# A change to a kernel

A Trainium2 kernel in Tile. Each change is traced through the code before it is run; then its result is given, and at the end why.

## The inputs

From the reference program:

~~~python
D_MODEL = 1024
BATCH = 1
SEQ = 256
DEPTH = 2
HEAD_DIM = 64
ROT_DIM = HEAD_DIM // 4
ROPE_THETA = 500000.0
NORM_EPS = 1e-6
NEG_INF = -1e30
MOBA_HEADS = 8
MOBA_BLOCK = 256
MOBA_TOPK = 3
MOBA_Q_CHUNK = 32
NSA_HEADS = 8
NSA_KV_HEADS = 2
NSA_GROUP = NSA_HEADS // NSA_KV_HEADS
NSA_CMP_LEN = 32
NSA_CMP_STRIDE = 16
NSA_CMP_HIDDEN = 256
NSA_SEL_BLOCK = 64
NSA_SEL_TOPK = 16
NSA_WINDOW = 512
NSA_Q_CHUNK = 32
NSA_FORCE = 1e4
DIFF_HEADS = 8
DIFF_QK_DIM = HEAD_DIM
DIFF_V_DIM = 2 * HEAD_DIM
DIFF_Q_CHUNK = 128
FFN_HIDDEN = -(-8 * D_MODEL // (3 * 256)) * 256
MOBA_W = MOBA_HEADS * HEAD_DIM
NSA_Q_W = NSA_HEADS * HEAD_DIM
NSA_KV_W = 3 * 2 * NSA_KV_HEADS * HEAD_DIM
NSA_GATE_W = 3 * NSA_HEADS
SPARSE_IN = 3 * MOBA_W + NSA_Q_W + NSA_KV_W + NSA_GATE_W
SPARSE_SPLITS = [MOBA_W, 2 * MOBA_W, 3 * MOBA_W, 3 * MOBA_W + NSA_Q_W, 3 * MOBA_W + NSA_Q_W + NSA_KV_W]
SPARSE_OUT = MOBA_W + NSA_Q_W
DIFF_OUT = DIFF_HEADS * DIFF_V_DIM
~~~

The reference program's inputs, by name, type and shape:

~~~text
x: float32 [1, 256, 1024]
c: float32 [1, 1024]
positions: int32 [1, 256]
ada_w: float32 [2, 1024, 6144]
ada_b: float32 [2, 6144]
attn_norm: float32 [2, 1024]
ffn_norm: float32 [2, 1024]
ffn_w_gate: float32 [2, 1024, 2816]
ffn_w_up: float32 [2, 1024, 2816]
ffn_w_down: float32 [2, 2816, 1024]
sp_w_in: float32 [1, 1024, 2840]
sp_w_out: float32 [1, 1024, 1024]
moba_q_norm: float32 [1, 64]
moba_k_norm: float32 [1, 64]
nsa_q_norm: float32 [1, 64]
nsa_k_norm: float32 [1, 3, 64]
nsa_cmp_pos: float32 [1, 2, 32, 64]
nsa_cmp_w1: float32 [1, 2, 32, 64, 256]
nsa_cmp_w2: float32 [1, 2, 256, 64]
diff_w_in: float32 [1, 1024, 3072]
diff_w_out: float32 [1, 1024, 1024]
diff_q_norm: float32 [1, 64]
diff_k_norm: float32 [1, 64]
diff_lambda: float32 [1, 4, 64]
diff_out_norm: float32 [1, 128]
~~~

## The kernel

This version passes the check below. Parts that the changes do not touch are left out, as marked.

~~~python
import math
from contextlib import ExitStack
import numpy as np
import concourse.bass as bass
import concourse.tile as tile
from concourse import bass_isa, mybir
from concourse._compat import with_exitstack
F32 = mybir.dt.float32
F32R = mybir.dt.float32r
I32 = mybir.dt.int32
AF = mybir.ActivationFunctionType
ALU = mybir.AluOpType
AX = mybir.AxisListType
P = 128
S = 256
D = 1024
FF = 2816
NT = S // P
KD = D // P
NEG = -1e30
EPS = 1e-6
RC = 0.703952253
RD = 1.68191391
RSEED = 520226633.0
TWO_PI = 2.0 * math.pi
C1 = 6.28125
C2 = float(np.float32(TWO_PI - C1))
C3 = float(np.float32(TWO_PI - C1 - C2))
RND = 12582912.0
INPLACE = False
NQ = 2
def weave(*gens):
    live = [[g, n, 0] for g, n in gens]
    while live:
        live.sort(key=lambda e: (e[2] + 0.5) / e[1])
        e = live[0]
        try:
            next(e[0])
            e[2] += 1
        except StopIteration:
            live.remove(e)
def drain(g):
    for _ in g:
        pass
@with_exitstack
def tile_trunk(ctx: ExitStack, tc: tile.TileContext, x, c, positions, ada_w, ada_b, attn_norm, ffn_norm,
               ffn_w_gate, ffn_w_up, ffn_w_down, sp_w_in, sp_w_out, moba_q_norm, moba_k_norm, nsa_q_norm,
               nsa_k_norm, nsa_cmp_pos, nsa_cmp_w1, nsa_cmp_w2, diff_w_in, diff_w_out, diff_q_norm,
               diff_k_norm, diff_lambda, diff_out_norm, out):
    nc = tc.nc
    V, A, T, G = nc.vector, nc.scalar, nc.tensor, nc.gpsimd
    cp = ctx.enter_context(tc.tile_pool(name="cp", bufs=1))
    wp = ctx.enter_context(tc.tile_pool(name="wp", bufs=1))
    sp = ctx.enter_context(tc.tile_pool(name="sp", bufs=1))
    pp = ctx.enter_context(tc.tile_pool(name="pp", bufs=1, space=bass.MemoryType.PSUM))
    bank_tiles = [pp.tile([P, 512], F32, name=f"bank{i}") for i in range(8)]
    bank_at = {}
    def bank(*group):
        i = bank_at.get(group, 0)
        bank_at[group] = i + 1
        return bank_tiles[group[i % len(group)]]
    ACC, SC, TR, OT, CB = [], [], [], [], []
    PT = []
    def banks(acc, sc, tr, ot, cb=(), pt=()):
        ACC[:], SC[:], TR[:], OT[:], CB[:], PT[:] = acc, sc, tr, ot, cb, pt
    banks([0, 1, 2], [4, 5], [6, 7], [3], [3])
    FACC = (0, 1, 2, 3)
    FGU = (4, 5, 6, 7)
    uid = [0]
    def nm(s):
        uid[0] += 1
        return f"{s}{uid[0]}"
    def tmp(shape, tag, bufs, dt=F32):
        return sp.tile(shape, dt, name=nm(tag), tag=tag, bufs=bufs)
    dma = nc.sync.dma_start
    def gdma(*a):
        return tc.keep_in_program_order(nc.gpsimd.dma_start(*a))
    closed = {}
    chain = []
    def mm(o, lhsT, rhs, start, stop):
        ins = T.matmul(o, lhsT=lhsT, rhs=rhs, start=start, stop=stop).ins
        key = o.tensor.name
        if start and key in closed:
            tc.add_manual_dep(ins, closed[key], mybir.DependencyInfo(mybir.DependencyClass.NoSync,
                                                                    mybir.DependencyReason.DATA))
        if stop:
            closed[key] = ins.name
        if chain:
            if chain[0]:
                tc.add_manual_dep(ins, chain[0], mybir.DependencyInfo(mybir.DependencyClass.NoSync,
                                                                     mybir.DependencyReason.DATA))
            chain[0] = ins.name
        return ins
    cs_raw = cp.tile([P, 8], F32, name="cs_raw")
    xs = cp.tile([P, NT, D], F32, name="xs")
    ident = cp.tile([P, P], F32, name="ident")
    ones = cp.tile([P, P], F32, name="ones")
    G.memset(ones, 1.0)
    tc.keep_in_program_order(G.affine_select(out=ident, in_=ones, pattern=[[1, P]], compare_op=ALU.is_equal, fill=0.0,
                                             base=0, channel_multiplier=-1))
    bias = cp.tile([P, D], F32, name="bias")
    cth = cp.tile([P, 8], F32, name="cth")
    cs = cp.tile([P, 8], F32, name="cs")
    dma(cs_raw, c[0].rearrange("(p t) -> p t", t=8))
    A.activation(out=cth, in_=cs_raw, func=AF.Tanh, scale=0.5)
    V.scalar_tensor_tensor(out=cs, in0=cth, scalar=1.0, in1=cs_raw, op0=ALU.add, op1=ALU.mult)
    V.tensor_scalar(out=cs, in0=cs, scalar1=0.5, scalar2=None, op0=ALU.mult)
    def rsqrt(src, n, eps, sign=1.0, eng=None):
        w = tmp([P, 16], "rs_w", 4)[:, 0:n]
        y = tmp([P, 16], "rs_y", 6)[:, 0:n]
        a = tmp([P, 16], "rs_a", 4)[:, 0:n]
        b = tmp([P, 16], "rs_b", 4)[:, 0:n]
        E = eng or (V if n == 1 else G)
        def scalar(o, i, m, c_):
            E.tensor_scalar(out=o, in0=i, scalar1=m, scalar2=c_, op0=ALU.mult, op1=ALU.add)
        def mul(o, i0, i1):
            E.tensor_tensor(out=o, in0=i0, in1=i1, op=ALU.mult)
        def add_mul(o, i, c_, j):
            if E is V:
                V.scalar_tensor_tensor(out=o, in0=i, scalar=c_, in1=j, op0=ALU.add, op1=ALU.mult)
            else:
                G.tensor_scalar(out=i, in0=i, scalar1=c_, scalar2=None, op0=ALU.add)
                mul(o, i, j)
        def yyw():
            if n == 1:
                V.scalar_tensor_tensor(out=a, in0=y, scalar=w, in1=y, op0=ALU.mult, op1=ALU.mult)
            else:
                mul(a, y, y)
                mul(a, a, w)
        scalar(w, src, -RC, -RC * eps)
        scalar(y.bitcast(I32), w.bitcast(I32), -0.5, RSEED)
        yyw()
        add_mul(y, a, RD, y)
        yyw()
        scalar(b, a, sign * 0.375 / (RC * RC), sign * 1.25 / RC)
        mul(b, b, a)
        add_mul(y, b, sign * 1.875, y)
        return y
    def split(src, hi, lo):
        i1 = A.activation(out=hi, in_=src, func=AF.Copy)
        i2 = V.tensor_tensor(out=lo, in0=src, in1=hi.bitcast(F32), op=ALU.subtract)
        return i1, i2
    hold = []
    anc = []
    def after(i, j):
        tc.add_manual_dep(i.ins, j.ins.name, mybir.DependencyInfo(mybir.DependencyClass.NoSync,
                                                                 mybir.DependencyReason.DATA))
    def raw_tile():
        return wp.tile([P, 1024], F32, name=nm("raw"), tag="raw", bufs=3)
    FIRST = [("nkv", 2), ("nkv", 2), ("tok4", 2), ("tok4", 2), ("qTm", 1), ("kTm", 1), ("vm", 1), ("kTn", 1),
             ("mod", 2), ("mod", 2), ("qT", 1), ("ada_acc", 2), ("araw", 2), ("araw", 2), None]
    def first_raw():
        if not FIRST:
            return raw_tile()
        at = FIRST.pop(0)
        if at is None:
            return bias
        if at[0] == "araw":
            return wp.tile([P, 1024], F32, name=nm("araw"), tag="araw", bufs=2)
        return tmp([P, 1024], *at)
    R6 = ("ring",) * 6
    units = dict(first=[], cyc=list(R6), n=0)
    def plan(first, cyc):
        units.update(first=list(first), cyc=list(cyc), n=0)
    def unit_tiles():
        if units["first"]:
            at = units["first"].pop(0)
        else:
            at = units["cyc"][units["n"] % len(units["cyc"])]
            units["n"] += 1
        if at == "ring":
            n = units["r"] = (units.get("r", -1) + 1) % 6
            return [(wp, f"{g}{n}", 1) for g in ("hi", "lo")]
        n = dict(araw=2, nkv=2, tok4=2, ada_acc=2)
        return [(wp if g == "araw" else sp, g, n.get(g, 1)) for g in (at if type(at) is tuple else (at, at))]
    def wunit(src, k, n):
        ht, lt = unit_tiles()
        m = k * n
        hi = ht[0].tile([P, 1024], F32R, name=nm(ht[1]), tag=ht[1], bufs=ht[2])
        once = INPLACE and lt[2] == 1
        raw = lt[0].tile([P, 1024], F32, name=nm(lt[1]), tag=lt[1], bufs=1) if once else raw_tile()
        dma(raw[:, 0:m].rearrange("p (k n) -> p k n", k=k), src)
        lo = lt[0].tile([P, 1024], F32R, name=nm(lt[1]), tag=lt[1], bufs=lt[2])
        i1, i2 = split(raw[:, 0:m], hi[:, 0:m], lo[:, 0:m])
        if hold:
            h = hold.pop(0)
            if h:
                after(i1, h[1])
                after(i2, h[0])
        return (hi[:, 0:m].rearrange("p (k n) -> p k n", k=k), lo[:, 0:m].rearrange("p (k n) -> p k n", k=k))
    def mm3(o, sh, sl, mh, ml, first, last):
        mm(o, lhsT=sh, rhs=mh, start=first, stop=False)
        mm(o, lhsT=sh, rhs=ml, start=False, stop=False)
        mm(o, lhsT=sl, rhs=mh, start=False, stop=last)
    rows = {}
    cols = {}
    gcol = cp.tile([P, 4, 8], F32, name="gcol")
    bcol = cp.tile([P, 12, 8], F32, name="bcol")
    pend = []
    def settle():
        while pend:
            pend.pop(0)()
    def ada(i, j, pin=False, lag=3):
        acc = tmp([P, D], "ada_acc", 2)
        gate = j in (2, 5)
        if gate:
            A.activation(out=acc, in_=bias, func=AF.Copy, scale=ident[:, i * 6 + j:i * 6 + j + 1])
        src = ada_w[i].rearrange("(p t) n -> p t n", t=8)
        for k in range(8):
            raw = wp.tile([P, 1024], F32, name=nm("araw"), tag="araw", bufs=2)
            ld = dma(raw, src[:, k, j * D:(j + 1) * D])
            if pin:
                tc.keep_in_program_order(ld)
            if k == 0 and not gate:
                A.activation(out=acc, in_=raw, func=AF.Copy, scale=cs[:, 0:1])
            else:
                ins = V.scalar_tensor_tensor(out=acc, in0=raw, scalar=cs[:, k:k + 1], in1=acc, op0=ALU.mult,
                                             op1=ALU.add)
                tc.keep_in_program_order(ins)
            if k == lag:
                settle()
            yield
        def rows_done():
            m = rows[(i, j)] = tmp([P, D], "mod", 2)
            for f in range(2):
                b = bank(*(TR or FGU))
                fs = slice(f * 512, (f + 1) * 512)
                mm(b, lhsT=ones, rhs=acc[:, fs], start=True, stop=True)
                A.activation(out=m[:, fs], in_=b, func=AF.Copy)
        def cols_done():
            b = bank(*(TR or FGU))
            V.memset(b[:, 0:256], 0.0)
            for g in range(4):
                mm(b[32 * g:32 * g + 1, 0:256], lhsT=ones[:, 0:1], rhs=acc[:, g * 256:(g + 1) * 256], start=True,
                   stop=True)
            col_done(i, j, slice(0, 8), row_groups_T(b, b[:, 256:512]))
        pend.append(rows_done if gate else cols_done)
    def row_group_mm(b, k, srcs):
        for g, r in enumerate(srcs):
            mm(b[32 * g:32 * g + 1, 0:256], lhsT=cs[:, k:k + 1], rhs=r, start=(k == 0), stop=(k == 7))
    def row_groups_T(b, bt):
        row = tmp([P, 512], "w2k", 4)[:, 0:256]
        A.activation(out=row, in_=b[:, 0:256], func=AF.Copy)
        for e in range(2):
            T.transpose(out=bt[:, e * P:(e + 1) * P], in_=row[:, e * P:(e + 1) * P], identity=ident)
        return bt[:, 0:256].rearrange("p (e g r) -> p g e r", e=2, g=4)[:, :, :, 0]
    def ada_pe(i, j, b):
        src = ada_w[i].rearrange("(p t) n -> p t n", t=8)
        V.memset(b[:, 0:256], 0.0)
        for k in range(8):
            raw = raw_tile()
            dma(raw, src[:, k, j * D:(j + 1) * D])
            row_group_mm(b, k, [raw[:, g * 256:(g + 1) * 256] for g in range(4)])
            yield
        if j in (2, 5):
            m = rows[(i, j)] = tmp([P, D], "mod", 2)
            row = tmp([P, 512], "w2k", 4)[:, 0:256]
            A.activation(out=row, in_=b[:, 0:256], func=AF.Copy)
            for f in range(2):
                b = bank(*TR)
                for g in range(2):
                    r = slice(32 * (2 * f + g), 32 * (2 * f + g) + 1)
                    mm(b[:, g * 256:(g + 1) * 256], lhsT=ones[r, :], rhs=row[r, :], start=True, stop=True)
                A.activation(out=m[:, f * 512:(f + 1) * 512], in_=b, func=AF.Copy)
        else:
            col_done(i, j, slice(0, 8), row_groups_T(b, bank(*TR)))
        yield
    def col_done(i, j, ks, b):
        if (i, j) not in cols:
            cols[(i, j)] = cp.tile([P, 8], F32, name=nm("col"))
        o = cols[(i, j)][:, ks]
        gc = gcol[:, j // 4 * 2 + i, ks]
        bc = bcol[:, i * 6 + j, ks]
        if len(b.shape) == 3:
            o, gc, bc = (a.rearrange("p (g e) -> p g e", e=2) for a in (o, gc, bc))
        V.tensor_tensor(out=o, in0=b, in1=bc, op=ALU.add)
        if j in (1, 4):
            V.scalar_tensor_tensor(out=o, in0=o, scalar=1.0, in1=gc, op0=ALU.add, op1=ALU.mult)
    early = tmp([P, 512], "w2k", 4)[:, 0:P]
    def ada_first(q, acc_bank, col_bank):
        src = ada_w[0].rearrange("(p t) n -> p t n", t=8)[:, :, 0:2 * D].rearrange("p t (j n) -> p t j n", j=2)
        W = D // NQ
        m = W // P
        V.memset(acc_bank[:, 0:2 * P], 0.0)
        for k in range(8):
            raw = first_raw().rearrange("p (j n) -> p j n", j=2)
            dma(raw, src[:, k, :, q * W:(q + 1) * W])
            for g in range(m):
                mm(acc_bank[32 * g:32 * g + 1, 0:2 * P].rearrange("p (j n) -> p j n", j=2), lhsT=cs[:, k:k + 1],
                   rhs=raw[:, :, g * P:(g + 1) * P], start=(k == 0), stop=(k == 7))
            if q == 0 and k in (1, 3):
                dma(xs[:, k // 2, :], x[0, k // 2 * P:(k // 2 + 1) * P, :])
            if q == 0 and k == 2:
                dma(early[0:96, :], ada_b.rearrange("i (t p) -> (i t) p", p=P))
                for n, w in enumerate((attn_norm, ffn_norm)):
# ... lines 296 to 308 left out
    def sumsq_x(t, f, ss, junk):
        fs = slice(f * 512, (f + 1) * 512)
        A.activation(out=junk[:, fs], in_=xs[:, t, fs], func=AF.Square, accum_out=ss[:, f:f + 1])
    def norm_stats(t, ss, xn):
        s1 = tmp([P, 1], "ss1", 2)
        V.tensor_tensor(out=s1, in0=ss[:, 0:1], in1=ss[:, 1:2], op=ALU.add)
        r = rsqrt(s1, 1, D * EPS)
        i1 = A.activation(out=xn[:, 0:512], in_=xs[:, t, 0:512], func=AF.Copy, scale=r)
        i2 = V.tensor_scalar(out=xn[:, 512:1024], in0=xs[:, t, 512:1024], scalar1=r, scalar2=None, op0=ALU.mult)
        return i2, i1
    def norm_T(t, f, xn, b):
        for k in range(4):
            T.transpose(out=(b[k % 2] if type(b) is tuple else b)[:, k * P:(k + 1) * P], in_=xn[:, f * 512 + k * P:f * 512 + (k + 1) * P], identity=ident)
    def norm_out(i, js, t, f, b, ht):
        sh, sc = cols[(i, js)], cols[(i, js + 1)]
        hf = tmp([P, 4, P], "w2k", 4)
        for k in range(4):
            kk = f * 4 + k
            if k % 2:
                V.tensor_scalar(out=hf[:, k, :], in0=(b[1] if type(b) is tuple else b)[:, k * P:(k + 1) * P], scalar1=sc[:, kk:kk + 1],
                                scalar2=sh[:, kk:kk + 1], op0=ALU.mult, op1=ALU.add)
                ks = slice(k - 1, k + 1)
                h = split(hf[:, ks], ht[0][:, ks, t * P:(t + 1) * P], ht[1][:, ks, t * P:(t + 1) * P])
            else:
                A.activation(out=hf[:, k, :], in_=(b[0] if type(b) is tuple else b)[:, k * P:(k + 1) * P], func=AF.Identity, scale=sc[:, kk:kk + 1],
                             bias=sh[:, kk:kk + 1])
        return h[1], h[0]
    def big():
        return sp.tile([P, 4, S], F32R, name=nm("bigT"), tag="bigT", bufs=6)
    def new_hts():
        return [(big(), big()) for _ in range(2)]
    HOLD = {(0, 3): (4, 0, 4, 0, 0), (1, 0): (0, 0, 0, 0, 0), (1, 3): (4, 0, 4, 0, 0)}
    def res_norm(t, bs, g, i, js, hts):
        last = hts is None
        ss = tmp([P, 2], "ss2", 2)
        xn = tmp([P, D], "xn", 2)
# ... lines 345 to 353 left out
        if not last:
            h = norm_stats(t, ss, xn)
            n0, n1, n2, n3, n4 = HOLD[(i, js)]
            if t == 0:
                hold[:] = [None] * n0 + [h] * n1
            else:
                hold.extend([h] * n3)
# ... lines 361 to 365 left out
    def proj_units(w, c0, n, us):
        return [wunit(w[u * 256:(u + 1) * 256, c0:c0 + n].rearrange("(k p) n -> p k n", p=P), 2, n) for u in us]
    def proj_mm(hts, o, t, u, wu):
        hi, lo = wu
        ts = slice(t * P, (t + 1) * P)
        for kk in range(2):
            k = u * 2 + kk
            hh, hl = hts[k // 4]
            mm3(o, hh[:, k % 4, ts], hl[:, k % 4, ts], hi[:, kk, :], lo[:, kk, :], k == 0, k == KD - 1)
    def proj(hts, w, c0, n, done, t_outer=False):
        bs = [bank(*ACC) for _ in range(NT)]
        if t_outer:
# ... lines 378 to 389 left out
    BS = [[bank_tiles[t * 2 + f] for f in range(2)] for t in range(NT)]
    def row_mm(t, k, ah, al, wu, first, last, fs=(0, 1)):
        hi, lo = wu
        for f in fs:
            c = slice(f * 512, (f + 1) * 512)
            mm3(BS[t][f], ah, al, hi[:, 0, c], lo[:, 0, c], first, last)
    def row_unit(w, k):
        return wunit(w[k * P:(k + 1) * P, :].rearrange("(k p) n -> p k n", p=P), 1, D)
    def out_proj(ots, w, order, g, nxt, pre=()):
        n = len(order)
        def one(t, m, wu, fs=(0, 1)):
            k = order[m]
            oh, ol = ots[k // 4]
            ts = slice(t * P, (t + 1) * P)
            row_mm(t, k, oh[:, k % 4, ts], ol[:, k % 4, ts], wu, m == 0, m == n - 1, fs)
        H = (3, 3)[nxt[0]]
        for m in range(H):
            wu = pre[m] if m < len(pre) else row_unit(w, order[m])
            for t in range(NT):
                one(t, m, wu)
            yield
        us = [pre[m] if m < len(pre) else row_unit(w, order[m]) for m in range(H, n)]
        for t in range(NT):
            chain[:] = chain or [None]
            for fs in ((0,), (1,)):
                for m in range(H, n):
                    one(t, m, us[m - H], fs)
            if t:
                chain[:] = []
            res_norm(t, BS, g, *nxt)
            yield
    def ffn(i, hts, nxt, before_tail):
        acts = {}
        NJ = FF // 256
        def gu_units(j, w):
            return [wunit(w[u * 512:(u + 1) * 512, j * 256:(j + 1) * 256].rearrange("(k p) n -> p k n", p=P), 4, 256)
                    for u in range(2)]
        def swish(dst, bg, bu):
            A.activation(out=dst, in_=bg, func=AF.Silu)
            V.tensor_tensor(out=dst, in0=dst, in1=bu, op=ALU.mult)
        def act_tile(j):
            act = tmp([P, 1024], ("qTm", "kTm", "vm")[j % 3], 1, F32R)
            acts[j] = (act[:, 0:512], act[:, 512:1024])
            return acts[j]
        def gate_up_first(js):
# ... lines 435 to 437 left out
            for t in range(NT):
                ts = slice(t * P, (t + 1) * P)
                for j in js:
                    ah, al = (a.rearrange("p (f n) -> p f n", f=2) for a in acts[j])
                    b = bank(4, 5)
                    for e in range(2):
                        for k in range(KD):
                            hi, lo = us[j][e][k // 4]
                            hh, hl = hts[k // 4]
                            mm3(b[:, e * 256:(e + 1) * 256], hh[:, k % 4, ts], hl[:, k % 4, ts], hi[:, k % 4, :],
                                lo[:, k % 4, :], k == 0, k == KD - 1)
                    th = tmp([P, 512], "w2k", 4)[:, 0:256]
                    swish(th, b[:, 0:256], b[:, 256:512])
# ... lines 451 to 455 left out
        def gate_up(j):
            res = []
            for w in (ffn_w_gate[i], ffn_w_up[i]):
                us = gu_units(j, w)
                b = bank(*FGU)
                for f in range(2):
                    for k in range(KD):
                        hi, lo = us[k // 4]
                        hh, hl = hts[k // 4]
                        cc = slice(f * P, (f + 1) * P)
                        mm3(b[:, f * S:(f + 1) * S], hi[:, k % 4, cc], lo[:, k % 4, cc], hh[:, k % 4, :],
                            hl[:, k % 4, :], k == 0, k == KD - 1)
                res.append(b)
# ... lines 469 to 472 left out
        def down_mm(t, k, wu, fs=(0, 1)):
            ah, al = acts[k // 2]
            cc = slice((k % 2) * S + t * P, (k % 2) * S + (t + 1) * P)
            row_mm(t, k, ah[:, cc], al[:, cc], wu, k == 0, k == FF // P - 1, fs)
        def down(j):
            for k in (2 * j, 2 * j + 1):
                wu = row_unit(ffn_w_down[i], k)
                for t in range(NT):
                    down_mm(t, k, wu)
                yield
        F, L = 2, 3
# ... lines 484 to 490 left out
        before_tail()
        tail = [None]
        ks = range(2 * (NJ - L), 2 * NJ)
        us = [row_unit(ffn_w_down[i], k) for k in ks]
        for t in range(NT):
# ... lines 496 to 501 left out
            chain[:] = keep
            res_norm(t, BS, rows[(i, 5)], *nxt)
            yield
    def sumsq(src, heads, dst):
        sq = tmp([P, 512], "w2k", 4)[:, 0:heads * 64].rearrange("p (h d) -> p h d", d=64)
        A.activation(out=sq, in_=src, func=AF.Square)
        V.tensor_reduce(out=dst, in_=sq, axis=AX.X, op=ALU.add)
    def rot(dst, src, t, tab, heads):
        u = tmp([P, 8, 16], "rot", 2)[:, 0:heads]
        V.tensor_tensor(out=u[:, :, 0:8], in0=src[:, :, 8:16],
                        in1=rn[:, t, tab:tab + 1, 0:8].broadcast_to([P, heads, 8]), op=ALU.mult)
        V.tensor_tensor(out=u[:, :, 8:16], in0=src[:, :, 0:8],
                        in1=rn[:, t, tab:tab + 1, 8:16].broadcast_to([P, heads, 8]), op=ALU.mult)
        V.tensor_tensor(out=dst[:, :, 0:16], in0=src[:, :, 0:16],
                        in1=rc[:, t, tab:tab + 1, :].broadcast_to([P, heads, 16]), op=ALU.mult)
        V.tensor_tensor(out=dst[:, :, 0:16], in0=dst[:, :, 0:16], in1=u, op=ALU.add)
    def tok4():
        a = tmp([P, 1024], "tok4", 2)
        return [a[:, t * 512:(t + 1) * 512] for t in range(NT)]
    def transpose4(src, dst, scale):
        b = bank(*(PT or TR))
        for k in range(4):
            T.transpose(out=b[:, k * P:(k + 1) * P], in_=src[:, k * P:(k + 1) * P], identity=ident)
        A.activation(out=dst, in_=b.rearrange("p (k n) -> p k n", k=4), func=AF.Copy, scale=scale)
    def evac(bs, heads=8):
        ss = tmp([P, NT, 8], "ss", 2)
        rs = [a.rearrange("p (h d) -> p h d", d=64) for a in tok4()]
        for t in range(NT):
            b3 = bs[t].rearrange("p (h d) -> p h d", d=64)
            kr = rs[t]
            A.activation(out=kr, in_=b3, func=AF.Copy)
            sumsq(b3, heads, ss[:, t, :])
        return rs, ss.rearrange("p t h -> p (t h)")
    def prep_q(qT, nrs, tab, scale):
        def done(bs):
            qs, ss = evac(bs)
            yield
            r = rsqrt(ss, 16, 64 * EPS, -1.0, None)
            for t in range(NT):
                rot(qs[t], qs[t], t, tab, 8)
                transpose4(qs[t].rearrange("p h d -> p (h d)"), qT[:, :, t * P:(t + 1) * P], scale)
            G.tensor_copy(out=nrs.rearrange("p t h -> p (t h)"), in_=r)
            yield
        return done
    def prep_k(kT, tab, scale):
        def done(bs):
            ks, ss = evac(bs)
            yield
            r = rsqrt(ss, 16, 64 * EPS, 1.0, None)
            for t in range(NT):
                V.tensor_tensor(out=ks[t], in0=ks[t],
                                in1=r[:, t * 8:(t + 1) * 8].unsqueeze(2).broadcast_to([P, 8, 64]), op=ALU.mult)
                rot(ks[t], ks[t], t, tab, 8)
                transpose4(ks[t].rearrange("p h d -> p (h d)"), kT[:, :, t * P:(t + 1) * P], scale)
                yield
        return done
    def prep_v(v):
        def done(bs):
            for t in range(NT):
                A.activation(out=v[t], in_=bs[t], func=AF.Copy)
            yield
        return done
    def setup_rope():
        brow = tmp([P, 512], "w2k", 4)
        posi = cp.tile([NT, P], I32, name="posi")
# ... lines 567 to 574 left out
        gq = cp.tile([P, 8, 16], F32, name="gq")
# ... lines 576 to 578 left out
        pos_r = cp.tile([NT, P], F32, name="pos_r")
# ... lines 580 to 584 left out
        ang = cp.tile([P, 2, NT, 8], F32, name="ang")
        red = cp.tile([P, 2, NT, 8], F32, name="red")
        trig = cp.tile([P, 2, NT, 8], F32, name="trig")
# ... lines 588 to 590 left out
        V.tensor_copy(out=ang[:, 1], in_=ang[:, 0])
        V.tensor_scalar(out=red[:, 0], in0=ang[:, 0], scalar1=1.0 / TWO_PI, scalar2=None, op0=ALU.mult)
        V.tensor_scalar(out=red[:, 1], in0=ang[:, 0], scalar1=1.0 / TWO_PI, scalar2=0.25, op0=ALU.mult, op1=ALU.add)
        V.tensor_scalar(out=red, in0=red, scalar1=RND, scalar2=None, op0=ALU.add)
        V.tensor_scalar(out=red, in0=red, scalar1=-RND, scalar2=None, op0=ALU.add)
        for cc in (C1, C2, C3):
            V.scalar_tensor_tensor(out=ang, in0=red, scalar=-cc, in1=ang, op0=ALU.mult, op1=ALU.add)
        V.tensor_scalar(out=ang[:, 1], in0=ang[:, 1], scalar1=math.pi / 2, scalar2=None, op0=ALU.add)
        V.tensor_scalar(out=ang, in0=ang, scalar1=3.1415925, scalar2=-3.1415925, op0=ALU.min, op1=ALU.max)
        A.activation(out=trig, in_=ang, func=AF.Sin)
        sinp, cosp = trig[:, 0], trig[:, 1]
        nsin = cp.tile([P, NT, 8], F32, name="nsin")
        V.tensor_scalar(out=nsin, in0=sinp, scalar1=-1.0, scalar2=None, op0=ALU.mult)
        for o, n in ((1, 1), (3, 3), (7, 1)):
            V.tensor_scalar(out=gq[:, o:o + n, :], in0=gq[:, o:o + n, :], scalar1=8.0, scalar2=None, op0=ALU.mult)
        for t in range(NT):
            for dst, h, g0, tr in ((rc, 0, 0, cosp), (rc, 1, 8, cosp), (rn, 0, 8, nsin), (rn, 1, 0, sinp)):
                V.tensor_tensor(out=dst[:, t, :, h * 8:(h + 1) * 8], in0=gq[:, :, g0:g0 + 8],
                                in1=tr[:, t, :].unsqueeze(1).broadcast_to([P, 8, 8]), op=ALU.mult)
    def setup_small(h):
        ga = cp.tile([6, 2, 64], F32, name="ga")
        gb = cp.tile([6, 2, 64], F32, name="gb")
        g8 = cp.tile([6, 1], F32, name="g8")
# ... lines 614 to 623 left out
        V.tensor_tensor(out=ga, in0=ga, in1=gb, op=ALU.mult)
        V.tensor_scalar(out=ga, in0=ga, scalar1=g8, scalar2=None, op0=ALU.mult)
        G.memset(ga[:, :, 0:16], 1.0)
        b = bank(*TR)
        T.transpose(out=b[:, 0:6], in_=ga.rearrange("p r d -> p (r d)"), identity=ident[0:6, 0:6])
        A.activation(out=fcol, in_=b[:, 0:6], func=AF.Copy)
        lsum = cp.tile([P, 2], F32, name="lsum")
        lscr = cp.tile([P, 64], F32, name="lscr")
# ... lines 632 to 636 left out
        V.tensor_tensor(out=nlam, in0=lsum[:, 1:2], in1=lsum[:, 0:1], op=ALU.subtract)
        V.tensor_scalar(out=nlam, in0=nlam, scalar1=-LAM_INIT, scalar2=None, op0=ALU.add)
        G.memset(maskc, 0.0)
        G.affine_select(out=maskc, in_=maskc, pattern=[[-1, S]], compare_op=ALU.is_ge, fill=NEG, base=P,
                        channel_multiplier=1)
        zeros = cp.tile([P, 16], F32, name="zeros")
# ... lines 643 to 652 left out
    LAM_INIT = 0.8 - 0.6 * float(np.exp(-0.3))
    fcol = cp.tile([P, 6], F32, name="fcol")
    rc = cp.tile([P, NT, 8, 16], F32, name="rc")
    rn = cp.tile([P, NT, 8, 16], F32, name="rn")
    nlam = cp.tile([P, 1], F32, name="nlam")
    lamp = tmp([P, 512], "od", 2)[:, 0:256].rearrange("p (a d) -> p a d", a=4)
    gout = cp.tile([P, P], F32, name="gout")
    posn = cp.tile([64, 64], F32, name="posn")
    w2s = cp.tile([P, 2, 2, 64], F32, name="w2s")
    w2d = cp.tile([P, 2, 2, 64], F32, name="w2d")
    maskc = cp.tile([P, S], F32, name="maskc")
    maskm = cp.tile([P, NT, 16], F32, name="maskm")
    valid0 = cp.tile([P, 16], F32, name="valid0")
    blk = cp.tile([P, 8], F32, name="blk")
    def fc(n):
        return fcol[:, n:n + 1]
# ... lines 669 to 685 left out
    SEG = ((0, P), (P, S))
    def normalise(s, sm):
        for t, (o, n) in enumerate(SEG):
            if t == 0:
                A.activation(out=s[:, o:o + n], in_=s[:, o:o + n], func=AF.Copy, scale=sm[:, t:t + 1])
            else:
                V.tensor_scalar(out=s[:, o:o + n], in0=s[:, o:o + n], scalar1=sm[:, t:t + 1], scalar2=None,
                                op0=ALU.mult)
    def transpose_map(s):
        b = bank(*TR)
        for k in range(3):
            T.transpose(out=b[:, k * P:(k + 1) * P], in_=s[:, k * P:(k + 1) * P], identity=ident)
        pT = tmp([P, 384], "pT", 4)
        A.activation(out=pT[:, 0:384], in_=b[:, 0:384], func=AF.Copy)
        return pT
    def av(os, vs, pTs, first, last):
        for o, v, pT in zip(os, vs, pTs):
            mm(o, lhsT=v(0), rhs=pT[:, 0:S], start=first, stop=False)
        for o, v, pT in zip(os, vs, pTs):
            mm(o[:, P:S], lhsT=v(1), rhs=pT[:, S:S + P], start=False, stop=last)
    def nsa_first(hts):
        w = sp_w_in[0]
        spec = [(1536, 512, (0, 1)), (2048, 512, (2, 3)), (2560, 280, (4, 5))]
        xn = [tmp([P, D], "xn", 2) for _ in range(NT)]
        def out_half(f):
            for t in range(NT):
                b = bank_tiles[6 + t if f or not t else 5]
                norm_T(t, f, xn[t], b)
                lst[:] = [norm_out(0, 0, t, f, b, hts[f])]
        lst = []
        def half(n, f, wus=None):
            c0, w_, bi = spec[n]
            for e in range(2):
                u = 2 * f + e
                wu = wus[e] if wus else proj_units(w, c0, w_, [u])[0]
                for t in range(NT):
                    proj_mm(hts, bank_tiles[bi[t]][:, 0:w_], t, u, wu)
        def stats():
            for t in range(NT):
                ss = tmp([P, 2], "ss2", 2)
                for e in range(2):
                    sumsq_x(t, e, ss, xn[t])
                norm_stats(t, ss, xn[t])
# ... lines 729 to 731 left out
        out_half(0)
        hold[:] = [None] + [lst[0]] * 5
        wus = [proj_units(w, c0, w_, (0, 1)) for c0, w_, _ in spec]
        ada_first(1, bank_tiles[7], bank_tiles[7])
# ... lines 736 to 744 left out
    def nsa_phase(hts):
        qT = tmp([P, 1024], "qT", 1).rearrange("p (k n) -> p k n", k=4)
        nrs = tmp([P, NT, 8], "nrs", 2)
        kvt = [tmp([P, 1024], "nkv", 2)[:, 0:768] for _ in range(NT)]
        kv = [a.rearrange("p (v r n) -> p v r n", v=2, r=3) for a in kvt]
        kr, vv = ([a.rearrange("p (v r g d) -> p v r g d", v=2, r=3, g=2)[:, e] for a in kvt] for e in range(2))
# ... lines 751 to 776 left out
        it = nsa_first(hts)
        qd = prep_q(qT, nrs, 2, fc(0))(next(it))
        next(qd)
        k0 = kv_done(0)(next(it))
        next(k0)
        next(qd)
        k1 = kv_done(1)(next(it))
        next(k1)
        next(k0)
        next(k1)
        yield
        kT = tmp([P, 1024], "kTn", 1).rearrange("p (r g n) -> p r g n", r=2, g=2)
        kd = []
        k4 = tok4()
        for t in range(NT):
            kd.append(k4[t].rearrange("p (a r d) -> p a r d", r=2, d=64))
# ... lines 793 to 813 left out
        for v in range(2):
# ... lines 815 to 833 left out
            for u in range(4):
                raw = raw_tile().rearrange("p (k n) -> p k n", k=4)
                dma(raw, w1[u * 512:(u + 1) * 512, :].rearrange("(k p) n -> p k n", p=P))
                for kk in range(4):
                    k = u * 4 + kk
                    mm(b[0:30, 0:256], lhsT=xb[:, k].rearrange("p g n -> p (g n)"), rhs=raw[:, kk, :],
                       start=(k == 0), stop=(k == 15))
                yield
            th = tmp([P, 512], "w2k", 4)[:, 0:256]
            A.activation(out=th[0:30, :], in_=b[0:30, 0:256], func=AF.Tanh, scale=0.5)
            V.scalar_tensor_tensor(out=th[0:30, :], in0=th[0:30, :], scalar=1.0, in1=b[0:30, 0:256], op0=ALU.add,
                                   op1=ALU.mult)
            V.tensor_scalar(out=th[0:30, :], in0=th[0:30, :], scalar1=0.5, scalar2=None, op0=ALU.mult)
            bt = bank(*TR)
            for e in range(2):
# ... lines 849 to 880 left out
        for t in range(NT):
            for pr in range(4):
                o = (t * 4 + pr) * 32
                mm(b[:, o:o + 32], lhsT=qT[:, pr, t * P:(t + 1) * P],
                   rhs=kcT[:, pr // 2].rearrange("p h n -> p (h n)"), start=True, stop=True)
        for t in range(NT):
# ... lines 887 to 908 left out
        yield
        box.update(qT=qT, nrs=nrs, kT=kT, vv=vv, gts=gts, vblk=vblk, pcT=pcT)
    box = {}
    def nsa_heads(oh, ol):
        qT, nrs, kT, vv, gts, vblk, pcT = (box[k] for k in ("qT", "nrs", "kT", "vv", "gts", "vblk", "pcT"))
        for pr in range(4):
            g = pr // 2
            ob = bank(*OT)
            os = [ob[e * 64:(e + 1) * 64, 0:S] for e in range(2)]
            for br in range(2):
                res = softmax_maps([(qT[e * 64:(e + 1) * 64, pr, :], kT[e * 64:(e + 1) * 64, br, g, :])
                                    for e in range(2)],
                                   [lambda t, h=pr * 2 + e: nrs[:, t, h:h + 1] for e in range(2)])
# ... lines 922 to 927 left out
                yield
                av(os, [lambda kc: vv[kc][:, 1 + br, g, :]] * 2, pTs, br == 0, False)
            for e, o in enumerate(os):
                mm(o, lhsT=vblk[:, pr * 2 + e, :], rhs=pcT, start=False, stop=True)
            anc.append(split(ob[:, 0:S], oh[:, pr, :], ol[:, pr, :])[::-1])
            yield
    def moba_proj(hts):
        w = sp_w_in[0]
        qT = tmp([P, 1024], "qTm", 1).rearrange("p (k n) -> p k n", k=4)
        kT = tmp([P, 1024], "kTm", 1).rearrange("p (k n) -> p k n", k=4)
        vt = tmp([P, NT, 512], "vm", 1)
        v = [vt[:, t, :] for t in range(NT)]
        nrs = tmp([P, NT, 8], "nrs", 2)
        box2.update(qT=qT, kT=kT, v=v, nrs=nrs)
        yield from proj(hts, w, 512, 512, prep_k(kT, 1, fc(4)))
        yield from proj(hts, w, 0, 512, prep_q(qT, nrs, 0, 1.0))
        yield from proj(hts, w, 1024, 512, prep_v(v))
    box2 = {}
    def moba_heads(oh, ol):
        qT, kT, v, nrs = (box2[k] for k in ("qT", "kT", "v", "nrs"))
        for pr in range(4):
            res = softmax_maps([(qT[e * 64:(e + 1) * 64, pr, :], kT[e * 64:(e + 1) * 64, pr, :]) for e in range(2)],
                               [lambda t, h=pr * 2 + e: nrs[:, t, h:h + 1] for e in range(2)])
            pTs = []
            for s, sm in res:
                V.reciprocal(out=sm, in_=sm)
                normalise(s, sm)
                pTs.append(transpose_map(s))
            yield
            ob = bank(*OT)
            av([ob[e * 64:(e + 1) * 64, 0:S] for e in range(2)],
               [lambda kc, h=pr * 2 + e: v[kc][:, h * 64:(h + 1) * 64] for e in range(2)], pTs, True, True)
            anc.append(split(ob[:, 0:S], oh[:, pr, :], ol[:, pr, :])[::-1])
            yield
    def diff_proj(hts, part, st):
        w = diff_w_in[0]
        qT = tmp([P, 1024], "qT" if part == 0 else "qTm", 1).rearrange("p (k n) -> p k n", k=4)
        kT = tmp([P, 1024], "kTn" if part == 0 else "kTm", 1).rearrange("p (k n) -> p k n", k=4)
        if part == 0:
            vt = tmp([P, NT, 512], "vm", 1)
            v = [vt[:, t, :] for t in range(NT)]
        else:
            v = [tmp([P, 1024], "nkv", 2)[:, 0:512] for _ in range(NT)]
        nrs = tmp([P, NT, 8], "nrs", 2)
        st[part] = (qT, kT, v, nrs)
        yield from proj(hts, w, 1024 + part * 512, 512, prep_k(kT, 7, fc(5)), part == 0)
        yield from proj(hts, w, part * 512, 512, prep_q(qT, nrs, 6, 1.0))
        yield from proj(hts, w, 2048 + part * 512, 512, prep_v(v))
    def diff_heads(part, st, oh, ol):
        qT, kT, v, nrs = st[part]
        def finish(pr, od, ss):
            r = rsqrt(ss, 4, P * EPS, 1.0, V)
            for h2 in range(2):
                hh = pr * 2 + h2
                b = bank(3)
                for t in range(NT):
                    V.scalar_tensor_tensor(out=od[:, h2, t, :], in0=od[:, h2, t, :],
                                           scalar=r[:, h2 * 2 + t:h2 * 2 + t + 1], in1=gout, op0=ALU.mult, op1=ALU.mult)
                    T.transpose(out=b[:, t * P:(t + 1) * P], in_=od[:, h2, t, :], identity=ident)
                anc.append(split(b[:, 0:S], oh[:, hh, :], ol[:, hh, :])[::-1])
                yield
        prev = None
        for pr in range(2):
            od = tmp([P, 512], "od", 2).rearrange("p (h t d) -> p h t d", h=2, t=NT)
            ss = tmp([P, 4], "dss", 3)
            for h2 in range(2):
                hh = pr * 2 + h2
                ps = softmax_maps([(qT[e * 64:(e + 1) * 64, hh, :], kT[e * 64:(e + 1) * 64, hh, :]) for e in range(2)],
                                  [lambda t, h=hh * 2 + e: nrs[:, t, h:h + 1] for e in range(2)])
                yield
                (s0, m0), (s1, m1) = ps
                V.reciprocal(out=m1, in_=m1)
                V.scalar_tensor_tensor(out=m1, in0=m1, scalar=nlam, in1=m0, op0=ALU.mult, op1=ALU.mult)
                V.reciprocal(out=m0, in_=m0)
                for t, (o, n) in enumerate(SEG):
                    V.scalar_tensor_tensor(out=s0[:, o:o + n], in0=s1[:, o:o + n], scalar=m1[:, t:t + 1],
                                           in1=s0[:, o:o + n], op0=ALU.mult, op1=ALU.add)
                aT = transpose_map(s0)
                ob = bank(*OT)
                vh = lambda kc: v[kc][:, hh * P:(hh + 1) * P]
                mm(ob[:, 0:P], lhsT=aT[:, 0:P], rhs=vh(0), start=True, stop=True)
                mm(ob[:, P:S], lhsT=aT[:, P:S], rhs=vh(0), start=True, stop=False)
                mm(ob[:, P:S], lhsT=aT[:, S:S + P], rhs=vh(1), start=False, stop=True)
                sq = tmp([P, 512], "w2k", 4)
                for t in range(NT):
                    A.activation(out=od[:, h2, t], in_=ob[:, t * P:(t + 1) * P], func=AF.Copy, scale=m0[:, t:t + 1])
                    A.activation(out=sq[:, t * P:(t + 1) * P], in_=od[:, h2, t], func=AF.Square,
                                 accum_out=ss[:, h2 * 2 + t:h2 * 2 + t + 1])
                yield
                if prev is not None:
                    yield from prev
                    prev = None
            fin = finish(pr, od, ss)
            if pr == 0:
                prev = fin
            else:
                yield from fin
    def first(g, n):
        for _ in range(n):
            if next(g, g) is g:
                return
            yield
    def late(*gens):
        for g in gens:
            yield from g
    hts = new_hts()
    FFN_PLAN = (("nkv", "araw") + R6 + (("qT", "kTn"), "tok4"), ("nkv",) + R6 + (("qT", "kTn"), "tok4"))
    np_ = nsa_phase(hts)
    next(np_)
    on = (big(), big())
    om = (big(), big())
    nh = nsa_heads(*on)
    weave((late(np_, first(nh, 6)), 22), (moba_proj(hts), 20), (ada(0, 2, pin=True), 9))
    hts = new_hts()
    banks([], [0, 1, 2], [4, 5], [6, 7])
    settle()
    plan((), R6)
    ordr = [4, 5, 6, 7, 0, 1, 2, 3]
    pre = [row_unit(sp_w_out[0], ordr[m]) for m in range(1)]
    weave((late(nh, moba_heads(*om)), 22), (late(*[ada_pe(0, j, bank_tiles[3]) for j in (4, 3)]), 14))
    plan(R6[1:] + (('qT', 'kTn'), 'tok4'), R6)
    banks([], [], FGU, [])
    drain(out_proj([om, on], sp_w_out[0], ordr, rows[(0, 2)], (0, 3, hts), pre))
    nxt = new_hts()
    mods = [ada(0, 5), ada(1, 1), ada(1, 0), ada(1, 2), ada(1, 4), ada(1, 3)]
    plan(*FFN_PLAN)
    weave((ffn(0, hts, (1, 0, nxt), settle), 45), (late(*mods), 54))
    settle()
    hts = nxt
    st = {}
    banks([0, 1, 2], [4, 5], [6, 7], [3])
    plan((), R6 + ("araw", "ada_acc"))
    drain(diff_proj(hts, 0, st))
    oa = (big(), big())
    weave((diff_heads(0, st, *oa), 12), (diff_proj(hts, 1, st), 18))
    ob_ = (big(), big())
    hts = new_hts()
    plan(R6 + (('qT', 'kTn'), 'tok4'), R6)
    banks([], [0, 1, 2], [4, 5], [6, 7])
    drain(diff_heads(1, st, *ob_))
    banks([], [], FGU, [])
    drain(out_proj([oa, ob_], diff_w_out[0], range(8), rows[(1, 2)], (1, 3, hts)))
    plan(*FFN_PLAN)
    weave((ffn(1, hts, (0, 0, None), settle), 45), (ada(1, 5), 30))
_INS = ['x', 'c', 'positions', 'ada_w', 'ada_b', 'attn_norm', 'ffn_norm', 'ffn_w_gate', 'ffn_w_up', 'ffn_w_down',
        'sp_w_in', 'sp_w_out', 'moba_q_norm', 'moba_k_norm', 'nsa_q_norm', 'nsa_k_norm', 'nsa_cmp_pos', 'nsa_cmp_w1',
        'nsa_cmp_w2', 'diff_w_in', 'diff_w_out', 'diff_q_norm', 'diff_k_norm', 'diff_lambda', 'diff_out_norm']
_OUTS = [((1, S, D), 'float32')]
def kernel(**inputs):
    import numpy as _np
    import concourse.bacc as _bacc
    import concourse.tile as _tile
    from concourse import mybir as _mybir
    from concourse.bass_utils import run_bass_kernel_spmd as _run
    nc = _bacc.Bacc("TRN2", target_bir_lowering=False, num_devices=1)
    arrays, args = {}, []
    for name in _INS:
        a = _np.ascontiguousarray(inputs[name])
        arrays[f"in_{name}_dram"] = a
        args.append(nc.dram_tensor(f"in_{name}_dram", a.shape, _mybir.dt.from_np(a.dtype), kind="ExternalInput").ap())
    for i, (shape, dtype) in enumerate(_OUTS):
        dt = _mybir.dt.from_np(_np.dtype(dtype))
        args.append(nc.dram_tensor(f"out_{i}_dram", shape, dt, kind="ExternalOutput").ap())
    with _tile.TileContext(nc, schedule_with_timeline_sim=True) as tc:
        tile_trunk(tc, *args)
    r = _run(nc, [arrays], core_ids=[0])
    got = tuple(r.results[0][f"out_{i}_dram"] for i in range(len(_OUTS)))
    return got[0]
~~~

## The check

Each version is built for the chip and then run in the instruction-level simulator with its race detector on. The run must end, and the outputs must be finite and agree with the reference within bounds. A version can fail by a data race, a semaphore race, a deadlock, NaN or inf, wrong values, a read of memory that it has not written, or a refusal by the build. The simulator fills memory that was never written with NaN and refuses most reads of bytes that still belong to an earlier tile. Tile gives a tile its slot at its first write; tiles of one tag take their slots in the order in which the code first writes them, while other ready work may be reordered; a deadlock over slots is found when the kernel is built. The race detector takes semaphore waits and drains, with what follows from them, as order. Queue order serves between TensorE's matmuls and transposes, except in the row-tile case below; on another engine it does not order a compute instruction's write after an earlier compute instruction's read, whatever the distance. It also counts as data races, when nothing orders them, two engines on one PSUM bank and 32-partition quadrant, reads included; two matmuls from different row tiles of one tiling mode into one bank and quadrant; and two Pool instructions in which different Q7 cores both read or both write the same 16 partitions, the cores being counted from each operand's start partition. A wait on an engine's compute instruction covers its earlier compute instructions. Most reads of SBUF or PSUM bytes last written under another tensor's name are refused, padding included.

## Change 1, to the kernel above

~~~diff
--- before.py
+++ after.py
@@ -27,7 +27,7 @@
 C2 = float(np.float32(TWO_PI - C1))
 C3 = float(np.float32(TWO_PI - C1 - C2))
 RND = 12582912.0
-INPLACE = False
+EARLY = ("nkv", "araw", "ada_acc")
 NQ = 2
 def weave(*gens):
     live = [[g, n, 0] for g, n in gens]
@@ -146,7 +146,7 @@
         tc.add_manual_dep(i.ins, j.ins.name, mybir.DependencyInfo(mybir.DependencyClass.NoSync,
                                                                  mybir.DependencyReason.DATA))
     def raw_tile():
-        return wp.tile([P, 1024], F32, name=nm("raw"), tag="raw", bufs=3)
+        return wp.tile([P, 1024], F32, name=nm("raw"), tag="raw", bufs=5)
     FIRST = [("nkv", 2), ("nkv", 2), ("tok4", 2), ("tok4", 2), ("qTm", 1), ("kTm", 1), ("vm", 1), ("kTn", 1),
              ("mod", 2), ("mod", 2), ("qT", 1), ("ada_acc", 2), ("araw", 2), ("araw", 2), None]
     def first_raw():
@@ -158,8 +158,8 @@
         if at[0] == "araw":
             return wp.tile([P, 1024], F32, name=nm("araw"), tag="araw", bufs=2)
         return tmp([P, 1024], *at)
-    R6 = ("ring",) * 6
-    units = dict(first=[], cyc=list(R6), n=0)
+    R5 = ("ring",) * 5
+    units = dict(first=[], cyc=list(R5), n=0)
     def plan(first, cyc):
         units.update(first=list(first), cyc=list(cyc), n=0)
     def unit_tiles():
@@ -169,18 +169,15 @@
             at = units["cyc"][units["n"] % len(units["cyc"])]
             units["n"] += 1
         if at == "ring":
-            n = units["r"] = (units.get("r", -1) + 1) % 6
-            return [(wp, f"{g}{n}", 1) for g in ("hi", "lo")]
+            return [wp.tile([P, 1024], F32R, name=nm(g), tag=g, bufs=5) for g in ("hi", "lo")]
         n = dict(araw=2, nkv=2, tok4=2, ada_acc=2)
-        return [(wp if g == "araw" else sp, g, n.get(g, 1)) for g in (at if type(at) is tuple else (at, at))]
+        return [(wp if g == "araw" else sp).tile([P, 1024], F32R, name=nm(g), tag=g, bufs=n.get(g, 1))
+                for g in (at if type(at) is tuple else (at, at))]
     def wunit(src, k, n):
-        ht, lt = unit_tiles()
+        raw = raw_tile()
+        hi, lo = unit_tiles()
         m = k * n
-        hi = ht[0].tile([P, 1024], F32R, name=nm(ht[1]), tag=ht[1], bufs=ht[2])
-        once = INPLACE and lt[2] == 1
-        raw = lt[0].tile([P, 1024], F32, name=nm(lt[1]), tag=lt[1], bufs=1) if once else raw_tile()
         dma(raw[:, 0:m].rearrange("p (k n) -> p k n", k=k), src)
-        lo = lt[0].tile([P, 1024], F32R, name=nm(lt[1]), tag=lt[1], bufs=lt[2])
         i1, i2 = split(raw[:, 0:m], hi[:, 0:m], lo[:, 0:m])
         if hold:
             h = hold.pop(0)
@@ -1031,7 +1028,7 @@
         for g in gens:
             yield from g
     hts = new_hts()
-    FFN_PLAN = (("nkv", "araw") + R6 + (("qT", "kTn"), "tok4"), ("nkv",) + R6 + (("qT", "kTn"), "tok4"))
+    FFN_PLAN = (EARLY + R5[1:] + (("qT", "kTn"), "tok4", "ring"), ("nkv",) + R5 + (("qT", "kTn"), "tok4"))
     np_ = nsa_phase(hts)
     next(np_)
     on = (big(), big())
@@ -1041,34 +1038,38 @@
     hts = new_hts()
     banks([], [0, 1, 2], [4, 5], [6, 7])
     settle()
-    plan((), R6)
+    plan((), R5)
     ordr = [4, 5, 6, 7, 0, 1, 2, 3]
     pre = [row_unit(sp_w_out[0], ordr[m]) for m in range(1)]
     weave((late(nh, moba_heads(*om)), 22), (late(*[ada_pe(0, j, bank_tiles[3]) for j in (4, 3)]), 14))
-    plan(R6[1:] + (('qT', 'kTn'), 'tok4'), R6)
+    plan(R5[1:] + (('qT', 'kTn'), 'tok4'), R5)
     banks([], [], FGU, [])
     drain(out_proj([om, on], sp_w_out[0], ordr, rows[(0, 2)], (0, 3, hts), pre))
     nxt = new_hts()
     mods = [ada(0, 5), ada(1, 1), ada(1, 0), ada(1, 2), ada(1, 4), ada(1, 3)]
     plan(*FFN_PLAN)
-    weave((ffn(0, hts, (1, 0, nxt), settle), 45), (late(*mods), 54))
+    f0 = ffn(0, hts, (1, 0, nxt), settle)
+    next(f0)
+    weave((f0, 44), (late(*mods), 58))
     settle()
     hts = nxt
     st = {}
     banks([0, 1, 2], [4, 5], [6, 7], [3])
-    plan((), R6 + ("araw", "ada_acc"))
+    plan(("nkv", "ring", "araw", "ada_acc"), R5 + ("araw", "ada_acc"))
     drain(diff_proj(hts, 0, st))
     oa = (big(), big())
     weave((diff_heads(0, st, *oa), 12), (diff_proj(hts, 1, st), 18))
     ob_ = (big(), big())
     hts = new_hts()
-    plan(R6 + (('qT', 'kTn'), 'tok4'), R6)
+    plan(R5 + (('qT', 'kTn'), 'tok4'), R5)
     banks([], [0, 1, 2], [4, 5], [6, 7])
     drain(diff_heads(1, st, *ob_))
     banks([], [], FGU, [])
     drain(out_proj([oa, ob_], diff_w_out[0], range(8), rows[(1, 2)], (1, 3, hts)))
     plan(*FFN_PLAN)
-    weave((ffn(1, hts, (0, 0, None), settle), 45), (ada(1, 5), 30))
+    f1 = ffn(1, hts, (0, 0, None), settle)
+    next(f1)
+    weave((f1, 44), (ada(1, 5), 30))
 _INS = ['x', 'c', 'positions', 'ada_w', 'ada_b', 'attn_norm', 'ffn_norm', 'ffn_w_gate', 'ffn_w_up', 'ffn_w_down',
         'sp_w_in', 'sp_w_out', 'moba_q_norm', 'moba_k_norm', 'nsa_q_norm', 'nsa_k_norm', 'nsa_cmp_pos', 'nsa_cmp_w1',
         'nsa_cmp_w2', 'diff_w_in', 'diff_w_out', 'diff_q_norm', 'diff_k_norm', 'diff_lambda', 'diff_out_norm']
~~~

### Trace

1. The diff, in order.
- `INPLACE` becomes `EARLY = ("nkv", "araw", "ada_acc")`.
- Tag `raw` goes from 3 to 5 bufs.
- `R6` becomes `R5`; the default `units["cyc"]` has five entries.
- `unit_tiles` now returns tiles. Tags `hi0..hi5` and `lo0..lo5` (1 buf each) become `hi` and `lo` (5 bufs each).
- `wunit` takes `raw` first, and the in-place branch is gone.
- `FFN_PLAN` has `ada_acc` as third unit, four rings in its opening, and a ring as tenth.
- Both `out_proj` plans use R5.
- `ffn(0)` and `ffn(1)` are advanced once by `next(...)` before their weaves; the weights are 44/58 and 44/30.
- The diff_proj plan opens with `nkv, ring, araw, ada_acc`.

2. Space. Each tile is 1024 × 4 = 4 KiB. Before: 12 ring tiles (48 KiB) + raw 12 + araw 8 = 68 KiB. After: 10 ring tiles (40 KiB) + raw 20 + araw 8 = 68 KiB. `sp` gains no tag and no larger tile. The total does not move.

3. Names. Every printed `R6` is replaced, `INPLACE` was read only in `wunit`, and `EARLY` is at module level before use. In the new `unit_tiles`, `at == "nkv"` gives the pair `("nkv","nkv")`, two tiles from a two-buf tag; `("qT","kTn")` gives one tile from each of two one-buf tags. `hi, lo` are F32R `[P, 1024]`, indexed by `hi[:, 0:m]` as before. `split` writes hi on ScalarE, then lo on VectorE, and `dma` writes exactly `raw[:, 0:m]` before either read. The operands and their engines are unchanged, and nothing is read before it is written.

4. Does calling `raw_tile()` before the hi/lo calls alter slot order? A slot is given at first write. raw is written by the DMA, hi by the activation, lo by the subtract, each in its own tag. For `ada_acc` twice, hi is first written before lo in code, and lo reads hi, so the two take both slots in that order.

5. `nsa_first`: `wus = [proj_units(w, c0, w_, (0, 1)) for c0, w_, _ in spec]` makes 3 × 2 = 6 units before any `half` consumes them, on the default cyc of rings. There used to be six separate rings; now there are five slots. Is this a cycle? hi number 6 needs one of the five held hi slots released; hi number 1's is enough, that is, after the matmuls of `half(0, 0, wus[0])` with e = 0. Those read unit 1 and `hts[0]` (u = 0, so k = 0, 1) and write banks 0 and 1. `hts[0]` is written by `out_half(0)`, earlier. None of it reads unit 6. Unit 6 is read only by n = 2, e = 1. The wait runs one way, provided the scheduler issues ready matmuls first, which the check's rule allows.

6. The same place, tag raw: unit 6's raw takes unit 1's slot, freed by split 1. `ada_first` calls `first_raw` 16 times in two passes; FIRST has 15 entries (the last gives `bias`), so call 16 is the seventh `raw`. It waits for split 2, which needs unit 2's hi/lo slots, free from the start. The `hold` list `[None] + [lst[0]]*5` ties units 2 to 6 to the `norm_out` instructions already emitted. The memset of bank 7 in `ada_first(1)` reads no unit. No edge leads back to unit 6. The lines that call `half` are left out (736 to 744); the data they touch is in the printed `half`.

7. First `out_proj`. `pre` takes ring allocation 1. Plan `R5[1:] + (("qT","kTn"), "tok4")` then R5: m = 1, 2 take ring, ring; m = 3..7 take ring, ring, qT/kTn, tok4, ring. That last one is the sixth ring and reuses `pre`'s slot. Its readers are `one(t, 0, wu)` for t = 0, 1, emitted before `us` is built. `chain` only orders the later matmuls. Live at once in `us`: three rings. The NSA heads that read qT/kTn are finished.

8. Second `out_proj`: m = 0..4 take five rings, m = 5 qT/kTn, m = 6 tok4, m = 7 a ring, which reuses m = 0's slot. m = 0 is consumed in the H = 3 loop. This order too runs forwards.

9. `ffn` opening. js appears to be two tiles, each with gate and up of two units: eight units live. They are nkv, araw, ada_acc, ring ×4, (qT, kTn). Four of five rings are held, and no tag is asked for twice beyond its bufs. `act_tile` uses qTm, kTm, vm, which are disjoint.

10. Does `ada_acc` as a unit collide with `ada`'s `acc`? Had the weave started alone, 0.5/58 < 0.5/44 would run ada(0,5) first and leave one slot for a unit that wants two, while acc is held until `rows_done`. `next(f0)` runs before the weave and emits the units first, if the first yield follows them (those lines are left out). Then ada(0,5)'s acc waits for the `gate_up_first` matmuls, whose inputs are hts and the units, nothing of ada. Before this, the acc of ada(0,2) was read by `rows_done` in `settle()`. In ffn(1) the earlier tenants are diff_proj units, and `mods` is settled.

11. Might the pinned `scalar_tensor_tensor` of ada hold up swish on VectorE? `keep_in_program_order` is applied to ada's instructions and not to swish. If it ordered every VectorE instruction, acc waiting for t = 1 matmuls, which need bank 4 read by swish at t = 0, could close a loop. Its reach is not shown. The old weave had ada's k = 1 araw behind the araw unit at almost the same place, so a reach that wide would bite there already. This leaves a small residue.

12. `ffn` tail. By the printed constants: 8 + 9·4 + 8·2 = 60 units before it, 10 from `first`, so 50 from an eight-entry cyc; 50 % 8 = 2. The six tail units are ring ×4, (qT, kTn), tok4. Four rings ≤ 5. Even a shifted window of six holds at most five rings.

13. The weave 44/58: mods have 48 yields, done near 48/58 = 0.83 of f0's weight, before the tail; the old figure was 48/54 = 0.89. rows(0,5) is emitted at ada(1,1) k = 3, and cols (1,1) and (1,0) after it, well before the tail. "mod" has 2 bufs: rows(1,2) takes the slot of rows(0,2), whose reads ended in out_proj. `before_tail` settles the rest. In ffn(1), ada(1,5) needs 9 advances at weight 30, which is early enough.

14. diff_proj: the first four units are nkv, ring, araw, ada_acc, all live under `t_outer`, with distinct tags. nkv is next asked for by `v` in part 1, after these matmuls. araw and ada_acc recur seven units apart, while a proj uses four.

15. Weighing. Bytes, operands and values are unchanged; only slots and order move, so wrong values or races are unlikely. The one real risk is a slot deadlock. The riskiest new access is the sixth unit's hi write in `nsa_first`, closed by the e = 0 matmuls of `half(0, 0, wus[0])`, which read only unit 1 and `hts[0]`. Second is the ada_acc unit, closed by `next(f0)`. The version should pass, with some doubt left for the unseen yields.

Verdict before the run: it passes the check (chance of passing: 82 in 100).

### Result

The version passed the check.

## Why change 1 passed

A near version deadlocked:

~~~text
DeadlockException: Deadlock detected!
Tile ada_acc417_2179 (needed by I-2182, InstTensorTensor from kernel.py::141) is waiting for a slot of tag 'ada_acc' of pool 'sp' (bufs=2); all of that tag's slots are held by ada_acc407_2160, ada_acc416_2178.
Tile araw436_2270 (needed by I-2271, InstDMACopy from kernel.py::208) is waiting for a slot of tag 'araw' of pool 'wp' (bufs=2); all of that tag's slots are held by araw413_2172, araw414_2173.
Tile nkv452_2514 (needed by I-2517, InstActivation from kernel.py::140) is waiting for a slot of tag 'nkv' of pool 'sp' (bufs=2); all of that tag's slots are held by nkv410_2166, nkv411_2167.
[cut]
~~~

From that version to this one:

~~~diff
--- before.py
+++ after.py
@@ -1049,5 +1049,7 @@
     mods = [ada(0, 5), ada(1, 1), ada(1, 0), ada(1, 2), ada(1, 4), ada(1, 3)]
     plan(*FFN_PLAN)
-    weave((ffn(0, hts, (1, 0, nxt), settle), 45), (late(*mods), 58))
+    f0 = ffn(0, hts, (1, 0, nxt), settle)
+    next(f0)
+    weave((f0, 44), (late(*mods), 58))
     settle()
     hts = nxt
@@ -1066,5 +1068,7 @@
     drain(out_proj([oa, ob_], diff_w_out[0], range(8), rows[(1, 2)], (1, 3, hts)))
     plan(*FFN_PLAN)
-    weave((ffn(1, hts, (0, 0, None), settle), 45), (ada(1, 5), 30))
+    f1 = ffn(1, hts, (0, 0, None), settle)
+    next(f1)
+    weave((f1, 44), (ada(1, 5), 30))
 _INS = ['x', 'c', 'positions', 'ada_w', 'ada_b', 'attn_norm', 'ffn_norm', 'ffn_w_gate', 'ffn_w_up', 'ffn_w_down',
         'sp_w_in', 'sp_w_out', 'moba_q_norm', 'moba_k_norm', 'nsa_q_norm', 'nsa_k_norm', 'nsa_cmp_pos', 'nsa_cmp_w1',
~~~

The tightest place is the start of `ffn(0)`. `EARLY = ("nkv", "araw", "ada_acc")` makes its third unit take both `ada_acc` slots, while `ada(0, 5)` needs one for `acc`. In the near version the weave compares 0.5/58 with 0.5/45, so ada runs first.

The message shows it. `ada_acc407_2160` fits ada's accumulator (by the name counter), `ada_acc416_2178` the unit's hi, and `ada_acc417_2179`, needed by an `InstTensorTensor`, its lo. The accumulator is freed only after all eight `araw` loads, but `araw436_2270` waits for `araw413_2172` and `araw414_2173`, the second unit. That unit is read again at t = 1. There `b = bank(4, 5)` returns to the bank whose t = 0 swish needs the up half, likely the third unit's matmuls. The nkv wait follows from the same blockage.

`next(f0)` emits the units before ada's first write, so `acc` waits for matmuls that need nothing from ada. The lines around the first yield are left out, but the names bear this out: in the near version the first three units' tiles (`nkv410_2166` to `ada_acc417_2179`) are named before `araw436_2270`, which fits ada's second load, and the weights (1.5/58 < 1.5/45) place that load after only one advance of `ffn(0)`.

The deciding rule is stated under "The check": a slot goes at first write, in code order within a tag. `next(f1)` is not what avoids the deadlock: 0.5/45 < 0.5/30 already started `ffn(1)` first.

On a chip. No chip run of this version is shown, and a pass in the simulator leaves that open.

The trace in hindsight. Step 10 decided it: it gave the exact failure of the near version (ada first, one slot left for a unit that wants two) and the line that prevents it. Recounted: 68 KiB before and after, 10 planned opening units, 60 units before the tail, 50 % 8 = 2, 48 yields of `mods`. Steps 5, 6, 9, 10, 12, 13 and 14 lean on left-out lines, and step 11 on a guess about the reach of `keep_in_program_order`. The pass settles the slot doubts of steps 10 and 11 for this build. Step 15 ranked the `nsa_first` ring first, although the `ada_acc` order was the tighter place.

To carry over. When a weight unit borrows both slots of a tag that a woven generator also uses for a long-lived accumulator, work out from the weave's weights which generator writes first, and check whether the accumulator's release needs slots that the blocked units hold.
